# A change to a kernel

A Trainium2 kernel in raw Bass. Each change is traced through the code before it is run; then its result is given, and at the end why.

## The inputs

From the reference program:

~~~python
D_MODEL = 1024
BATCH = 1
SEQ = 512
DEPTH = 1
GDN_HEADS = 8
GDN_DK = 128
GDN_DV = 128
SSD_HEADS = 16
SSD_HEADDIM = 64
SSD_GROUPS = 2
SSD_STATE = 128
CONV_K = 4
CHUNK = 64
D_FF = 2816
FFN_CONV_K = 3
EPS = 1e-6
GDN_QK = GDN_HEADS * GDN_DK
GDN_V = GDN_HEADS * GDN_DV
SSD_D = SSD_HEADS * SSD_HEADDIM
SSD_BC = SSD_GROUPS * SSD_STATE
SSD_HPG = SSD_HEADS // SSD_GROUPS
MIX_WIDTH = GDN_V + SSD_D
GDN_CONV_CH = 2 * GDN_QK + GDN_V
SSD_CONV_CH = SSD_D + 2 * SSD_BC
IN_SPLITS = (GDN_QK, GDN_QK, GDN_V, GDN_V, GDN_HEADS, GDN_HEADS,
             SSD_D, SSD_D, SSD_BC, SSD_BC, SSD_HEADS)
D_IN_PROJ = sum(IN_SPLITS)
DEPTH_2 = 2
Q_BLOCK = 128
NORM_EPS = 1e-6
SB_HEADS = 8
SB_HEAD_DIM = 64
SB_WIDTH = SB_HEADS * SB_HEAD_DIM
POOL_WINDOWS = (2, 4, 8, 16)
POOL_GROUPS = len(POOL_WINDOWS)
POOL_WIDTH = D_MODEL - SB_WIDTH
POOL_GROUP_DIM = POOL_WIDTH // POOL_GROUPS
EVEN_IN_WIDTH = 3 * SB_WIDTH + POOL_WIDTH
EVEN_MIX_WIDTH = SB_WIDTH + POOL_WIDTH
GLA_HEADS = 4
def setup_inputs(seed=0):
    out = dict(first_inputs(seed))
    for name, value in second_inputs(seed + 1).items():
        if name != "x":
            out[name + "_2"] = value
    return out
def setup_inputs(seed=0):
    import zlib
    import numpy as np
    out = dict(_drawn_inputs(seed))
    spreads = {}
    factors = {'ffn_conv_b': 2.775,
     'mix_norm_even_2': 5.283,
     'sb_q_gain_2': 8.0,
     'sb_k_gain_2': 8.0,
     'mix_norm_odd_2': 4.386,
     'gla_b_a_2': 26.933,
     'gla_o_gain_2': 23.639,
     'ffn_norm_2': 4.37,
     'ffn_conv_b_2': 8.0}
    for name, (base, spread) in spreads.items():
        noise = np.random.default_rng([zlib.crc32(name.encode()), seed]).standard_normal(out[name].shape)
        drawn = base * np.exp(spread * noise) if base else spread * noise
        out[name] = __import__('jax').numpy.asarray(drawn.astype(out[name].dtype))
    for name, factor in factors.items():
        out[name] = (out[name] * factor).astype(out[name].dtype)
    return out
~~~

## The kernel

This version passes the check below. Parts that the changes do not touch are left out, as marked.

~~~python
from contextlib import ExitStack
import numpy as np
import concourse.bass as bass
from concourse import mybir
F32 = mybir.dt.float32
F32R = mybir.dt.float32r
ALU = mybir.AluOpType
ACT = mybir.ActivationFunctionType
P = 128
S = 512
D = 1024
KD = D // P
# ... lines 13 to 15 left out
TILE = 4 * S
LINE = 128
RAW = 4
SPLIT = 2
# ... lines 20 to 22 left out
class Columns:
    def __init__(self):
        self.start, self.n = {}, 0
    def add(self, name, n):
# ... lines 27 to 37 left out
def program(nc, x_in, w8, w11, par_in, cst_in, small_in, out, plan):
    cols = columns()
    ctx = ExitStack()
    with ctx:
# ... lines 42 to 48 left out
        HH = fixed("HH", [P, KD * S], F32R)
        HL = fixed("HL", [P, KD * S], F32R)
# ... lines 51 to 57 left out
        FREE = (top[0] + LINE - 1) // LINE * LINE
        TMP = (nc.sbuf_usable_end - 6 * TILE) // LINE * LINE
        def place(name, n, offset, dt=F32):
            assert offset >= FREE and offset + 4 * n <= nc.sbuf_usable_end, name
            return nc.alloc_sbuf_tensor_at(name, [P, n], dt, offset=offset)
        ident, ones, upper, lower, halves = (cst[:, k * P:(k + 1) * P] for k in range(5))
        neg_lower, neg_ones, hidden = (cst[:, k * P:(k + 1) * P] for k in range(12, 15))
        level = [cst[:, (5 + k) * P:(6 + k) * P] for k in range(7)]
        def col(name, k=0, n=1):
            c = cols.start[name] + k
            return par[:, c:c + n]
        def dcol(name, k):
            return par[:, bass.ds(k + cols.start[name], 1)]
        def tile(t, k):
            return t[:, k * S:(k + 1) * S]
        def dtile(t, k):
            return t[:, bass.ds(k * S, S)]
        sq = [place(f"sq{j}", S, TMP + j * TILE) for j in range(2)]
# ... lines 76 to 87 left out
        acc = [ctx.enter_context(nc.psum_tensor(f"acc{j}", [P, S], F32)) for j in range(2)]
        bank = [ctx.enter_context(nc.psum_tensor(f"bank{j}", [P, S], F32)) for j in range(2, 8)]
        ss = bank[0]
        sems = {}
        def sem(name):
            if name not in sems:
                sems[name] = ctx.enter_context(nc.semaphore(name))
            return sems[name]
# ... lines 96 to 131 left out
        def split_lo(dve, u, i, per, kt, first=None, behind=SPLIT):
            hi, lo = (whi[u % SPLIT], wlo[u % SPLIT]) if first is None else first
# ... lines 134 to 151 left out
        def fan(pe, c, hi, lo, ready, after=None):
# ... lines 153 to 166 left out
        def multiply(pe, u, t, i, per, per_t, kt, hi, lo, start=True, stop=True, ready=None, part=None, c=None):
# ... lines 168 to 235 left out
        def squares_pool(pool, c, buffers, total):
            for k in range(1, KD - 1):
                pool.wait_ge(sq_ready, c["sq"] + k + 1)
                if k > 1:
                    pool.wait_ge(sq_added, c["add"] + k - 1)
                nc.gpsimd.tensor_tensor(total[:, :], total[:, :], buffers[k % 2][:, :], ALU.add).then_inc(sq_added, 1)
        def squares_pe(pe, c, total):
            pe.wait_ge(sq_added, c["add"] + KD - 2)
            nc.tensor.matmul(ss[:, :], ones, total[:, :], start=True, stop=False).then_inc(sq_summed, 1)
        def last_square_pe(pe, c, buffers):
            pe.wait_ge(sq_ready, c["sq"] + KD)
# ... lines 247 to 252 left out
        def later_low(dve, c, gain, k):
            dve.wait_ge(hh_ready, c["hh"] + k + 1)
            nc.vector.scalar_tensor_tensor(out=tile(HL, k), in0=tile(X, k), scalar=col(gain[0], gain[1] + k),
                                           in1=tile(HH, k).bitcast(F32), op0=ALU.mult,
                                           op1=ALU.subtract).then_inc(h_ready, 1)
        def later_pool(pool, c):
            for k in range(1, POOLED):
                pool.wait_ge(sq_ready, c["sq"] + k + 1)
                if k > 1:
                    pool.wait_ge(sq_added, c["add"] + k - 1)
                nc.gpsimd.tensor_tensor(tile(squares, 0), tile(squares, 0), tile(squares, k), ALU.add).then_inc(sq_added, 1)
        def later_pe(pe, c, k0=POOLED, k1=KD):
            for k in range(k0, k1):
                pe.wait_ge(sq_ready, c["sq"] + k + 1)
# ... lines 267 to 269 left out
            pe.wait_ge(sq_added, c["add"] + POOLED - 1)
            nc.tensor.matmul(ss[:, :], ones, tile(squares, 0), start=False, stop=True).then_inc(sq_summed, 1)
        def scale(dve, c, j, i=None, per=0, u=None):
# ... lines 273 to 277 left out
        def norm_pool(pool, c, hi=HH, lo=HL):
            for k in range(KD):
                pool.wait_ge(hh_ready, c["hh"] + k + 1)
                nc.gpsimd.tensor_tensor(tile(lo, k), hn[k % 2][:, :], tile(hi, k).bitcast(F32),
                                        ALU.subtract).then_inc(h_ready, 1)
# ... lines 283 to 285 left out
        def post_dve(dve, c, y, gain, later, later_gain):
            dve.wait_ge(rms_ready, c["rms"] + 1)
            for k in range(KD + 1):
# ... lines 289 to 295 left out
                if k < KD:
                    dve.wait_ge(hn_ready, c["hn"] + k + 1)
                    nc.vector.tensor_tensor(tile(X, k), tile(X, k), hn[k % 2][:, :], ALU.add).then_inc(x_ready, 1)
# ... lines 299 to 306 left out
        def up_act(act, c):
            u0, t0, p0 = c["u"], c["t"], c["pair"]
            def body(g, i):
                def n(base, per):
                    return at(base + per * g, i, per)
                for j in range(4):
# ... lines 313 to 322 left out
                    nc.scalar.activation(taps[j][:, :], a[:, :], ACT.Identity, scale=w(2), bias=w(3)).then_inc(tap_ready, 1)
                    if g == 0 and j == 1 and c["fan"] == 2:
                        split_hi(act, u0 + 4, None, 0, KD)
                    if j % 2:
# ... lines 327 to 331 left out
                        nc.scalar.activation(o, taps[j - 1][:, :], ACT.Copy).then_inc(fh_ready, 1)
            groups(act, KF // 2, body, 2)
        def up_dve(dve, c):
            u0, t0 = c["u"], c["t"]
            def body(g, i):
                def n(base, per):
                    return at(base + per * g, i, per)
                for j in range(4):
# ... lines 340 to 346 left out
                    nc.vector.scalar_tensor_tensor(out=taps[j][:, 1:S], in0=a[:, 0:S - 1], scalar=w(1),
                                                   in1=taps[j][:, 1:S], op0=ALU.mult,
                                                   op1=ALU.add).then_inc(conv_step, 1)
                    dve.wait_ge(conv_step, n(c["conv"] + j + 1, 4))
                    nc.vector.scalar_tensor_tensor(out=taps[j][:, 2:S], in0=a[:, 0:S - 2], scalar=w(0),
                                                   in1=taps[j][:, 2:S], op0=ALU.mult,
                                                   op1=ALU.add).then_inc(acc_read, 1)
            groups(dve, KF // 2, body, 2)
        def up_pool(pool, c):
            t0, p0 = c["t"], c["pair"]
            def body(g, i):
                def n(base, per):
                    return at(base + per * g, i, per)
                for b in range(2):
# ... lines 361 to 367 left out
                    nc.gpsimd.tensor_tensor(o, taps[2 * b][:, :], h.bitcast(F32), ALU.subtract).then_inc(f_ready, 1)
# ... lines 369 to 386 left out
        def back_pe(pe, c, kt, units, hi, lo, ready, square=False, first=None):
# ... lines 388 to 422 left out
        def back_dve(dve, c, kt, units, kt_next, dst=None, ahead=None):
            per = 4 // units
            def body(g, i):
                for j in range(4):
                    if (j + 1) % units == 0:
                        t, k = c["t"] + per * g + j // units, at(per * g + j // units, i, per)
                        x, y = (tile if i is None else dtile)(X, k), dst and (tile if i is None else dtile)(dst, k)
                        dve.wait_ge(unit_done, at(c["u"] + 4 * g + j + 1, i, 4))
                        if dst:
                            dve.wait_ge(sq_ready, at(c["sq"] + per * g + j // units + 1, i, per))
                            nc.vector.tensor_copy(y, acc[t % 2][:, :]).then_inc(acc_read, 1)
                        else:
                            nc.vector.tensor_tensor(x, x, acc[t % 2][:, :], ALU.add).then_inc(acc_read, 1)
# ... lines 436 to 445 left out
        GH, GC, CH = 4, 8, 64
        off = [FREE]
        def scratch(name, tiles):
            t = place(name, tiles * S, off[0])
            off[0] += tiles * TILE
            assert off[0] <= TMP
# ... lines 452 to 455 left out
        gla_decay = place("gla_decay", GH * GC, FREE + 43 * TILE)
        gla_abs, gla_min, gla_cum, gla_exp0, gla_exp1 = (place(n, S, TMP + k * TILE) for k, n in
                                                         enumerate(("gla_abs", "gla_min", "gla_cum", "gla_exp0", "gla_exp1")))
        gla_exp = [gla_exp0, gla_exp1]
        gla_sq = [place(f"gla_sq{j}", S, FREE + j * TILE) for j in range(2)]
        gla_rs = [place(f"gla_rs{j}", S, FREE + (2 + j) * TILE) for j in range(4)]
        PH, PL = place("PH", KD * S, FREE + 8 * TILE, F32R), place("PL", KD * S, FREE + 34 * TILE, F32R)
# ... lines 463 to 468 left out
        def gla_act(act, c):
            u0, t0 = c["u"], c["t"]
            def read(j, out, func=ACT.Copy, scale=1.0, rows=P):
# ... lines 472 to 475 left out
                nc.scalar.activation(out, accum(c, j)[0:rows, :], func, scale=scale).then_inc(acc_read, 1)
                if j == 1:
                    split_hi(act, u0 + 4, None, 0, KD)
            def head_rms(h):
                act.wait_ge(g_sum, 2 * h + 2)
                nc.scalar.activation(gla_rs[h][:, :], bank[h][:, :], ACT.Ln, scale=1 / 256, bias=col("eps")).then_inc(g_ln, 1)
                act.wait_ge(g_ln, h + 1)
                nc.scalar.activation(gla_rs[h][:, :], gla_rs[h][:, :], ACT.Exp, scale=-0.5).then_inc(g_rs, 1)
            def gates(h):
                act.wait_ge(g_diff, h + 1)
                nc.scalar.activation(gla_exp[h % 2][:, :], gla_exp[h % 2][:, :], ACT.Exp,
                                     scale=1 / 16).then_inc(g_exp, 1)
                nc.scalar.activation(gla_decay[:, h * GC:(h + 1) * GC], gla_cum[:, CH - 1:S:CH], ACT.Exp,
                                     scale=1 / 16).then_inc(g_exp, 1)
            log_exp(act)
            read(0, gla_low[0:16, :], rows=16)
            for h in range(GH):
# ... lines 493 to 496 left out
                nc.scalar.activation(gla_abs[:, :], bank[h % 2][:, :], ACT.Abs, bias=col("gla_b", h)).then_inc(g_abs, 1)
                act.wait_ge(g_abs, h + 1)
                nc.scalar.activation(gla_abs[:, :], gla_abs[:, :], ACT.Exp, scale=-1.0).then_inc(g_soft, 1)
                act.wait_ge(g_soft, 2 * h + 1)
                nc.scalar.activation(gla_abs[:, :], gla_abs[:, :], ACT.Ln, bias=1.0).then_inc(g_soft, 1)
# ... lines 502 to 507 left out
            for h in range(GH):
                read(Q0 + h, tile(gla_q, h), scale=P ** -0.5)
# ... lines 510 to 516 left out
            for j in range(2 * GH):
                if j >= 2:
                    act.wait_ge(g_sum, j - 1)
                nc.scalar.activation(gla_sq[j % 2][:, :], tile(gla_o, j), ACT.Square).then_inc(g_sq, 1)
# ... lines 521 to 524 left out
        def gla_o_act(act, n):
            act.wait_ge(g_odone, n + 1)
            nc.scalar.activation(gla_o[:, :].rearrange("p (j t) -> p j t", t=S)[:, :, n * CH:(n + 1) * CH],
                                 bank[4 + n % 2][:, :].rearrange("p (j t) -> p j t", t=CH), ACT.Copy).then_inc(g_ocopied, 1)
        def split_high(act, c):
            for k in range(KD):
                act.wait_ge(hn_ready, c["hn"] + k + 1)
                nc.scalar.activation(tile(PH, k), hn[k % 2][:, :], ACT.Copy).then_inc(hh_ready, 1)
        def gla_dve(dve, c):
            u0, t0 = c["u"], c["t"]
            def lo(j):
                scale(dve, c, j)
                if j >= 2:
                    split_lo(dve, u0 + j + 2, None, 0, KD)
# ... lines 539 to 542 left out
            lo(0)
            dve.wait_ge(g_reset, 2)
            for h in range(GH):
                lo(K0 + h)
                b = bank[h % 2]
                dve.wait_ge(g_abs, h + 1)
                nc.vector.tensor_scalar(gla_min[:, :], b[:, :], col("gla_b", h), 0.0, ALU.add, ALU.min).then_inc(g_step, 1)
                dve.wait_ge(g_soft, 2 * h + 2)
                dve.wait_ge(g_step, 3 * h + 1)
                nc.vector.tensor_tensor(gla_min[:, :], gla_min[:, :], gla_abs[:, :], ALU.subtract).then_inc(g_step, 1)
# ... lines 553 to 555 left out
                nc.vector.tensor_tensor_scan(gla_cum[:, :], tile(gla_reset, 0), gla_min[:, :], 0.0, ALU.mult,
                                             ALU.add).then_inc(g_step, 1)
                dve.wait_ge(g_step, 3 * h + 3)
                cum = gla_cum[:, :].rearrange("p (n t) -> p n t", t=CH)
                nc.vector.tensor_tensor(gla_exp[h % 2][:, :].rearrange("p (n t) -> p n t", t=CH),
                                        cum[:, :, CH - 1:CH].to_broadcast([P, GC, CH]), cum,
                                        ALU.subtract).then_inc(g_diff, 1)
                if h:
                    kdec(h - 1)
            for j in range(2 * GH):
                lo(V0 + j)
# ... lines 567 to 569 left out
            for h in range(GH):
                lo(Q0 + h)
# ... lines 572 to 575 left out
            for n in range(GC):
                lo(R0 + n)
                for h in range(GH):
# ... lines 579 to 586 left out
                    else:
                        dve.wait_ge(g_state, 4 * (n - 1) + h + 1)
                        nc.vector.scalar_tensor_tensor(out=new, in0=old, scalar=gla_decay[:, h * GC + n:h * GC + n + 1],
                                                       in1=kv, op0=ALU.mult, op1=ALU.add).then_inc(g_state, 1)
            for k in range(KD):
                dve.wait_ge(g_rs, k // 2 + 1)
                nc.vector.scalar_tensor_tensor(out=tile(gla_o, k), in0=tile(gla_o, k), scalar=col("gla_gain", k % 2),
# ... lines 594 to 612 left out
        def gla_pe(pe, c):
            u0, t0 = c["u"], c["t"]
            def mult(j):
                multiply(pe, u0 + j, t0 + j, None, 0, 0, KD, HH, HL, c=c)
# ... lines 617 to 655 left out
            for n in range(GC):
                mult(R0 + n)
                if n % 2 == 0:
# ... lines 659 to 662 left out
                    for h in range(GH):
                        for m in range(2):
                            lo = CH * m
                            last = nc.tensor.matmul(bank[2 * m + h // 2][:, (h % 2) * 256:(h % 2 + 1) * 256],
                                                    gla_ktok[lo:lo + CH, h * S + (n // 2) * P:h * S + (n // 2 + 1) * P],
                                                    gla_vtok[lo:lo + CH, (n // 2) * D + h * 256:(n // 2) * D + (h + 1) * 256],
# ... lines 669 to 677 left out
        off[0] = FREE
        NP, HD = 4, 64
        MH = place("MH", KD * S, off[0], F32R)
        ML = place("ML", KD * S, off[0] + KD * TILE, F32R)
        off[0] += 2 * KD * TILE
        sb_sp, sb_w, sb_vtok, sb_xb = (scratch(n, 4) for n in ("sb_sp", "sb_w", "sb_vtok", "sb_xb"))
        sb_raw, sb_qn, sb_kn, sb_win = (scratch(n, 2) for n in ("sb_raw", "sb_qn", "sb_kn", "sb_win"))
        sb_vf, sb_pooled = sb_w, sb_sp
        b_vturned, b_vcopied, b_win, b_count, b_pooled, b_pool = (sem("sb_" + n) for n in (
            "v_turned", "v_copied", "window_step", "counted", "pooled", "pool_projected"))
        b_sq, b_sum, b_ln, b_rs, b_n = (sem("sb_" + n) for n in ("sq_ready", "sum_done", "ln_ready", "rs_ready", "qk_normed"))
        b_z, b_abs, b_soft, b_sp, b_arg, b_w, b_o = (sem("sb_" + n) for n in (
            "z_done", "act_step", "log_ready", "softplus_ready", "arg_done", "weights_ready", "o_done"))
# ... lines 691 to 708 stand in the diff
                act.wait_ge(unit_done, u0 + j + 1)
                if j >= 3:
                    split_hi(act, u0 + j + 2, None, 0, KD)
                if turned:
                    act.wait_ge(b_vturned, turned)
                act.wait_ge(scaled, c["scaled"] + j + 1)
                nc.scalar.activation(out, accum(c, j)[:, :], ACT.Copy).then_inc(acc_read, 1)
            def high(k):
                act.wait_ge(hn_ready, c["hn"] + k + 1)
                nc.scalar.activation(tile(MH, k), hn[k % 2][:, :], ACT.Copy).then_inc(hh_ready, 1)
            def read_qk(m):
                if m >= 2:
                    act.wait_ge(b_n, m - 1)
                if m == 0:
# ... lines 723 to 741 stand in the diff
            for j in range(4):
                read(4 + j, tile(sb_xb, j))
            log_exp(act)
            read_qk(0)
            rms_qk(0)
            high(0)
            high(1)
            read_qk(1)
# ... lines 750 to 779 stand in the diff
            def lo(j):
                scale(dve, c, j)
                if j >= 3:
                    split_lo(dve, u0 + j + 2, None, 0, KD)
            def turned(j):
                dve.wait_ge(b_vturned, j + 1)
                nc.vector.tensor_copy(sb_vtok[:, :].rearrange("p (c v) -> p c v", c=4)[:, :, j * P:(j + 1) * P],
                                      bank[j % 2][:, :].rearrange("p (c v) -> p c v", c=4)).then_inc(b_vcopied, 1)
            def to_hn(k, wait, src, scalar):
                dve.wait_ge(*wait)
                if k >= 2:
                    dve.wait_ge(h_ready, c["h"] + k - 1)
                nc.vector.tensor_scalar(hn[k % 2][:, :], src, scalar, None, ALU.mult).then_inc(hn_ready, 1)
            def pooled(g):
                dve.wait_ge(b_win, 2 * (g + 1) + g * (g + 1))
                w, win = 2 << g, tile(sb_win, g % 2)
                nc.vector.tensor_tensor(win[:, 0:16], win[:, 0:16], col("pool_count", 16 * g, 16), ALU.mult).then_inc(b_count, 1)
                dve.wait_ge(b_count, g + 1)
                if g >= 2:
                    dve.wait_ge(b_pool, g - 1)
                nc.vector.scalar_tensor_tensor(out=tile(sb_pooled, g % 2), in0=win, scalar=1.0 / w, in1=tile(sb_xb, g),
                                               op0=ALU.mult, op1=ALU.subtract).then_inc(b_pooled, 1)
            def normed(m):
# ... lines 803 to 809 stand in the diff
            for j in range(3):
                lo(j)
            turned(0)
            lo(3)
            turned(1)
            turned(2)
            for j in range(4):
                lo(4 + j)
                turned(3) if j == 0 else None
                if j:
                    pooled(j - 1)
                if j >= 2:
                    to_hn(j - 2, (b_pool, j - 1), bank[2 + j % 2][:, :], col("pool_scale", j - 2))
            dve.wait_ge(b_gain, 1)
            lo(8)
            pooled(3)
            normed(0)
            to_hn(2, (b_pool, 3), bank[2][:, :], col("pool_scale", 2))
# ... lines 828 to 856 stand in the diff
            for g in range(4):
                src, win = tile(sb_xb, g), tile(sb_win, g % 2)
                pool.wait_ge(acc_read, c["t"] + 4 + g + 1)
                for d in range(g + 1):
                    sh, dst = 1 << d, win if (g - d) % 2 == 0 else tile(sb_raw, 0)
                    if g >= 2 and d <= 1:
                        pool.wait_ge(b_pooled, g - 1)
                    if step:
                        pool.wait_ge(b_win, step)
                    nc.gpsimd.tensor_copy(dst[:, 0:sh], src[:, 0:sh]).then_inc(b_win, 1)
                    nc.gpsimd.tensor_tensor(dst[:, sh:S], src[:, sh:S], src[:, 0:S - sh], ALU.add).then_inc(b_win, 1)
                    src, step = dst, step + 2
            nc.gpsimd.tensor_copy(sb_cr[:, 0:P], ident).then_inc(b_const, 1)
            nc.gpsimd.tensor_copy(sb_cr[:, P:4 * P], cst[:, 12 * P:15 * P]).then_inc(b_const, 1)
            def low(k):
                pool.wait_ge(hh_ready, c["hh"] + k + 1)
                nc.gpsimd.tensor_tensor(tile(ML, k), hn[k % 2][:, :], tile(MH, k).bitcast(F32),
# ... lines 874 to 885 stand in the diff
            def mult(j):
                multiply(pe, u0 + j, t0 + j, None, 0, 0, KD, HH, HL, c=c)
            pe.wait_ge(small_loaded, 16)
            def project_pool(g):
                pe.wait_ge(b_pooled, g + 1)
                if g >= 2:
                    pe.wait_ge(hn_ready, c["hn"] + g - 1)
                nc.tensor.matmul(bank[2 + g % 2][:, :], small[:, S + g * P:S + (g + 1) * P], tile(sb_pooled, g % 2),
# ... lines 894 to 933 stand in the diff
                if i:
                    pe.wait_ge(hn_ready, c["hn"] + 4 + i)
                for kb in range(4):
# ... lines 937 to 944 stand in the diff
                if j >= 2:
                    pe.wait_ge(b_vcopied, j - 1)
                turn(pe, bank[j % 2], tile(sb_vf, j % 2)).then_inc(b_vturned, 1)
            first_units(pe, c)
            mult(3)
            turn_v(0)
            for j in range(4):
                mult(4 + j)
                if j == 0:
                    turn_v(1)
                    turn_v(2)
                if j == 1:
                    turn_v(3)
                if j >= 2:
                    project_pool(j - 2)
            mult(8)
            project_pool(2)
            mult(9)
            sum_qk(0)
# ... lines 964 to 979 stand in the diff
        def scratch1(name, n, dt=F32):
            t = place(name, n * S, off[0], dt)
            off[0] += n * TILE
            assert off[0] <= FREE + 32 * TILE
            return t
        O = place("O", 8 * S, FREE + 32 * TILE)
        DL = place("DL", 8 * S, FREE + 32 * TILE, F32R)
        DH = place("DH", 8 * S, FREE + 40 * TILE, F32R)
        Y1 = place("Y1", 8 * S, FREE + 24 * TILE)
        sq1 = [place(f"sq1_{j}", S, FREE + (20 + j) * TILE) for j in range(2)]
        tab0 = FREE + 48 * TILE
        t_soft, t_ld, t_exp, t_nbe, t_beta, t_neg, t_sum, t_negsum = (place(n, k, tab0 + 4 * o) for n, k, o in (
# ... lines 992 to 994 left out
        l_tab, l_arg, l_soft = (place("l_" + n, S, FREE + k * TILE) for k, n in enumerate(("tab", "arg", "soft")))
# ... lines 996 to 1003 left out
        def head_of(table, cols_, base, h):
            v = table[:, base:base + NC * cols_].rearrange("p (c n) -> p c n", c=NC)
            return v[:, :, h:h + 1].to_broadcast([P, NC, P])
        def head_col(table, k, h):
            return table[:, k + h:k + h + 1]
        a_steps, a_pe, a_dve = sem("tables_act"), sem("tables_pe"), sem("tables_dve")
        def tables_in_act(act, c):
            act.wait_ge(unit_done, c["u"] + 1)
            split_hi(act, c["u"] + 2, None, 0, KD)
            nc.scalar.activation(l_tab[0:32, :], acc[c["t"] % 2][0:32, :], ACT.Copy).then_inc(acc_read, 1)
        def tables_act(act):
            nc.scalar.activation(t_neg[:, :], col("rows", 24, 24), ACT.Exp).then_inc(a_steps, 1)
            act.wait_ge(a_dve, 2)
            nc.scalar.activation(l_soft[:, 0:128], l_arg[:, 0:128], ACT.Abs).then_inc(a_steps, 1)
            act.wait_ge(a_steps, 2)
            nc.scalar.activation(l_soft[:, 0:128], l_soft[:, 0:128], ACT.Exp, scale=-1.0).then_inc(a_steps, 1)
            act.wait_ge(a_steps, 3)
            nc.scalar.activation(l_soft[:, 0:128], l_soft[:, 0:128], ACT.Ln, bias=1.0).then_inc(a_steps, 1)
        def beta_act(act):
            act.wait_ge(a_dve, 3)
            beta = t_beta[:, :].rearrange("p (c n) -> p c n", c=NC)
            nc.scalar.activation(beta, by_chunk(t_soft)[:, :, 0:8], ACT.Exp, scale=-1.0).then_inc(a_steps, 1)
        def sums_exp_act(act):
            act.wait_ge(a_pe, 4)
            nc.scalar.activation(t_exp[:, :], bank[1][:, 0:288], ACT.Exp).then_inc(a_steps, 1)
            sums = bank[1][:, 0:96].rearrange("p (c n) -> p c n", c=NC)[:, :, 0:8]
            for table, sign in ((t_sum, 1.0), (t_negsum, -1.0)):
                nc.scalar.activation(table[:, :].rearrange("p (c n) -> p c n", c=NC), sums, ACT.Copy,
                                     scale=sign).then_inc(a_steps, 1)
        def tables_dve(dve):
# ... lines 1034 to 1036 left out
            nc.vector.tensor_tensor(arg[:, :, 8:32], ps[:, :, 8:32],
                                    col("rows", 0, 24).unsqueeze(1).to_broadcast([P, NC, 24]), ALU.add).then_inc(a_dve, 1)
        def softplus_dve(dve):
            dve.wait_ge(a_steps, 4)
            dve.wait_ge(a_dve, 2)
            nc.vector.scalar_tensor_tensor(out=t_soft[:, :], in0=l_arg[:, 0:128], scalar=0.0, in1=l_soft[:, 0:128],
                                           op0=ALU.max, op1=ALU.add).then_inc(a_dve, 1)
# ... lines 1044 to 1063 left out
        def at_tile(name, k, n=1):
            return place(name, n * S, FREE + k * TILE)
        c_tap, c_step, c_silu = sem("l_tap_ready"), sem("l_conv_step"), sem("l_silu_ready")
        def tap_act(act, c, cv):
            nc.scalar.activation(cv.out, acc[(c["t"] + cv.unit) % 2][:, :], ACT.Identity, scale=par[:, cv.col + 3:cv.col + 4],
                                 bias=par[:, cv.col + 4:cv.col + 5]).then_inc(c_tap, 1)
        def tap_dve(dve, c, cv, b):
            a, o = acc[(c["t"] + cv.unit) % 2], cv.out
# ... lines 1072 to 1075 left out
            nc.vector.scalar_tensor_tensor(out=o[:, b:S], in0=a[:, 0:S - b], scalar=par[:, cv.col + 3 - b:cv.col + 4 - b],
                                           in1=o[:, b:S], op0=ALU.mult, op1=ALU.add
                                           ).then_inc(acc_read if b == 3 else c_step, 1)
        class Conv:
            def __init__(self, out, unit, col0, m):
                self.out, self.unit, self.col, self.m = out, unit, col0, m
# ... lines 1082 to 1090 left out
        l_ors = place("l_ors", S, tab0 + (664 * 4 + LINE - 1) // LINE * LINE)
# ... lines 1092 to 1126 left out
        def prep_act(act, c):
            u0, t0 = c["u"], c["t"]
            def rms(p, i):
# ... lines 1130 to 1133 left out
                nc.scalar.activation(l_rs[k][:, :], bank[k][:, :], ACT.Ln, bias=col("eps")).then_inc(s_step, 1)
                act.wait_ge(s_step, 8 * p + i + 3)
                nc.scalar.activation(l_rs[k][:, :], l_rs[k][:, :], ACT.Exp, scale=-0.5).then_inc(s_rs, 1)
# ... lines 1137 to 1141 left out
            for h in range(1, NH + 1):
# ... lines 1143 to 1153 left out
                for k, conv in enumerate((conv_q, conv_k)):
# ... lines 1155 to 1157 left out
                    nc.scalar.activation(l_sq[k][:, :], conv[p % 2][:, :], ACT.Square).then_inc(s_sq, 1)
# ... lines 1159 to 1172 left out
                for k in range(NC):
                    nc.scalar.activation(chunk(l_e, k), chunk(bank[2], k), ACT.Abs,
                                         bias=head_col(t_negsum, 8 * k, p)).then_inc(s_step, 1)
                act.wait_ge(s_step, 8 * p + 8)
                nc.scalar.activation(l_e[:, :], l_e[:, :], ACT.Exp, scale=-1.0).then_inc(s_e, 1)
                if p:
                    act.wait_ge(g_qd, p)
                nc.scalar.activation(l_eg[:, :], bank[2][:, :], ACT.Exp).then_inc(s_egb, 1)
# ... lines 1181 to 1193 left out
        def inverse_dve(dve, batch, j0, j1):
            n, rows, base = 16 * FIRST_BATCH, slice(0, 16 * FIRST_BATCH), 63 * batch
# ... lines 1196 to 1200 left out
            for j in range(j0, j1):
# ... lines 1202 to 1208 left out
                nc.vector.tensor_tensor(x[:, j + 1:32, 0:j + 1], x[:, j + 1:32, 0:j + 1], t, ALU.subtract).then_inc(c_inv, 1)
# ... lines 1210 to 1304 left out
        def yt_act(act, h, l):
# ... lines 1306 to 1312 left out
            nc.scalar.activation(l_yt[:, :], bank[4][:, :], ACT.Copy).then_inc(s_yt, 1)
        def z_act(act, c, h):
# ... lines 1315 to 1321 left out
            nc.scalar.activation(l_z[h % 2][:, :], acc[(c["t"] + 18 + 2 * h) % 2][:, :], ACT.Silu).then_inc(acc_read, 1)
# ... lines 1323 to 1328 left out
        def o_rms_act(act, h):
            act.wait_ge(p_osum, h + 1)
            nc.scalar.activation(l_ors[:, :], bank[3][:, :], ACT.Ln, scale=1.0 / P, bias=col("eps")).then_inc(s_oln, 1)
            act.wait_ge(s_oln, h + 1)
            nc.scalar.activation(l_ors[:, :], l_ors[:, :], ACT.Exp, scale=-0.5).then_inc(s_ors, 1)
        def heads_act(act, c):
            u0 = c["u"]
            def vn(h, k):
# ... lines 1337 to 1339 left out
                nc.scalar.activation(l_vn[k % 2], bank[0][:, P:2 * P], ACT.Copy).then_inc(s_vn, 1)
# ... lines 1341 to 1345 left out
            for h in range(NH):
# ... lines 1347 to 1379 left out
                nc.scalar.activation(l_t[:, :], bank[1 + h % 2][:, :], ACT.Square).then_inc(s_sqo, 1)
# ... lines 1381 to 1393 left out
        def heads_dve(dve, c):
# ... lines 1395 to 1416 left out
            def state(h, k):
# ... lines 1418 to 1420 left out
                else:
                    dve.wait_ge(c_st, 3 * h + k)
                    nc.vector.scalar_tensor_tensor(out=l_state, in0=l_state, scalar=head_col(t_exp, 96 + 24 * k, h),
                                                   in1=bank[0][:, 2 * P:3 * P], op0=ALU.mult, op1=ALU.add).then_inc(c_st, 1)
            def rest(h, k):
                dve.wait_ge(p_p1, 3 * h + k)
                nc.vector.scalar_tensor_tensor(out=l_r, in0=bank[0][:, 0:P], scalar=head_col(t_nbe, 8 * k, h),
                                               in1=chunk(l_vb, k), op0=ALU.mult, op1=ALU.add).then_inc(c_r, 1)
            def normed(h):
                dve.wait_ge(s_ors, h + 1)
                nc.vector.scalar_tensor_tensor(out=l_t[:, :], in0=bank[1 + h % 2][:, :], scalar=col("gdn_norm"), in1=l_ors[:, :],
                                               op0=ALU.mult, op1=ALU.mult).then_inc(c_t, 1)
# ... lines 1433 to 1510 left out
        def heads_pe(pe, c):
            def unit(n, part):
                multiply(pe, c["u"] + n, c["t"] + n, None, 0, 0, KD, HH, HL, part=part)
            def blocks(out, lhs, rhs, l, odd):
# ... lines 1515 to 1713 left out
        def rest_act(act, c, k):
# ... lines 1715 to 1717 left out
            if REST[k][1]:
                w = cols.start["ssd_conv"] + 5 * REST[k][1]
                nc.scalar.activation(REST[k][0][:, :], acc[t % 2][:, :], ACT.Identity, scale=par[:, w + 3:w + 4],
                                     bias=par[:, w + 4:w + 5]).then_inc(c_tap, 1)
# ... lines 1722 to 1741 left out
        def rest_pe(pe, c, k, part=None):
            u, t, _ = unit_counts(c, k)
            multiply(pe, u, t, None, 0, 0, KD, HH, HL, part=part)
        def ssd_act(act, c):
# ... lines 1746 to 1791 left out
            def high(g):
                for k in range(4):
                    act.wait_ge(d_o, 4 * g + k + 1)
                    nc.scalar.activation(tile(HH, 4 * g + k), sd_x[g][k], ACT.Copy).then_inc(hh_ready, 1)
# ... lines 1796 to 1803 left out
        def ssd_dve(dve, c):
# ... lines 1805 to 1865 left out
            def normed(g):
                dve.wait_ge(d_rs, g + 1)
                for k in range(4):
                    nc.vector.scalar_tensor_tensor(out=sd_x[g][k], in0=sd_x[g][k],
                                                   scalar=col("ssd_norm", 4 * g + k), in1=sd_t[:, :], op0=ALU.mult,
                                                   op1=ALU.mult).then_inc(d_o, 1)
# ... lines 1872 to 1885 left out
            def low(g):
                for k in range(4 * g, 4 * g + 4):
                    dve.wait_ge(hh_ready, c["hh"] + 8 + k + 1)
                    nc.vector.tensor_tensor(tile(HL, k), sd_x[g][k % 4], tile(HH, k).bitcast(F32), ALU.subtract).then_inc(h_ready, 1)
# ... lines 1890 to 2029 left out
        def mix_pe(pe, c):
            for m, (k, h) in enumerate(MIX):
# ... lines 2032 to 2035 left out
                hi, lo = ((DH, DL), (HH, HL))[h]
# ... lines 2037 to 2080 left out
        for at_, (kind, arg) in enumerate(plan):
# ... lines 2082 to 2140 left out
        block = ctx.enter_context(nc.Block())
# ... lines 2142 to 2286 left out
def kernel(**a):
# ... lines 2288 to 2328 left out
    q, k, v, r, low = np.split(a["w_in_odd_2"], [S, 2 * S, 2 * S + D, 2 * S + 2 * D], axis=1)
# ... lines 2330 to 2344 left out
~~~

## The check

Each version is built for the chip and then run in the instruction-level simulator with its race detector on. The run must end, and the outputs must be finite and agree with the reference within bounds. A version can fail by a data race, a semaphore race, a deadlock, NaN or inf, wrong values, a read of memory that it has not written, or a refusal by the build. The simulator fills memory that was never written with NaN and refuses most reads of bytes that still belong to an earlier tile.

## Change 1, to the kernel above

~~~diff
--- before.py
+++ after.py
@@ -691,18 +691,40 @@
         b_gain = sem("sb_gain_scaled")
         sb_qgain = place("sb_qgain", 1, TMP - 32)
         sb_rs, sb_ln = scratch("sb_rs", 1), scratch("sb_ln", 1)
-        b_const, b_hi, b_hi0, b_lo = (sem("sb_" + n) for n in ("constants_ready", "high_ready", "high0_ready", "low_ready"))
+        b_const, b_hi, b_bound, b_lo = (sem("sb_" + n) for n in ("constants_ready", "high_ready", "bounded_ready", "low_ready"))
         off[0] += TILE
         sb_cr = place("sb_cr", S, off[0] - TILE, F32R)
         ident_r, neg_lower_r, neg_ones_r, hidden_r = (sb_cr[:, k * P:(k + 1) * P] for k in range(4))
         off[0] += TILE
         assert off[0] <= TMP
-        win0 = FREE + 38 * TILE
-        sb_hi = [place("sb_hi0", S, win0, F32R), place("sb_hi1", S, win0 + TILE, F32R), place("sb_hi2", S, off[0] - TILE, F32R)]
-        sb_lo = place("sb_lo", 4 * S, FREE + 16 * TILE, F32R)
-        sb_weights = [sb_w, sb_xb]
+        sb_f, sb_r = (place(n, 28 * S, FREE + 16 * TILE, dt) for n, dt in (("sb_f", F32), ("sb_r", F32R)))
+        SP_AT = {(0, 0): (0, 0), (0, 1): (1, 128), (0, 2): (2, 256), (0, 3): (1, 0),
+                 (1, 0): (3, 0), (1, 1): (4, 128), (1, 2): (2, 0), (1, 3): (4, 0)}
+        W_AT = {(0, 0): (5, 0), (0, 1): (6, 128), (0, 2): (7, 256), (0, 3): (6, 0),
+                (1, 0): (12, 0), (1, 1): (13, 128), (1, 2): (7, 0), (1, 3): (13, 0)}
+        HI_AT = {(0, 0): (14, 0), (0, 1): (15, 128), (0, 2): (22, 256), (1, 0): (23, 0), (1, 1): (27, 128), (1, 2): (22, 0)}
+        Z_AT = {(0, 0): (0, 0), (0, 1): (1, 128), (0, 2): (2, 256), (0, 3): (1, 0),
+                (1, 0): (3, 0), (1, 1): (5, 128), (1, 2): (2, 0), (1, 3): (5, 0)}
+        LINEAR = 20.0
+        def queries(at_, kb, q):
+            return slice(at_[1] + (q - kb) * P, at_[1] + (4 - kb) * P)
+        def of_block(t, table, b, q=None):
+            return tile(t, table[b][0])[:, queries(table[b], b[1], b[1] if q is None else q)]
+        def z_of(b, q=None):
+            return bank[Z_AT[b][0]][:, queries(Z_AT[b], b[1], b[1] if q is None else q)]
+        SCORED = [(0, 3), (1, 3), (0, 1), (1, 1), (0, 2), (1, 0), (0, 0), (1, 2)]
+        BLOCKS = [(0, 3), (0, 1), (0, 0), (0, 2), (1, 2), (1, 3), (1, 1), (1, 0)]
+        PARTED = [b for b in BLOCKS if b[1] < 3]
+        SUMMED = [(0, 3), (0, 1), (0, 0), (1, 3), (0, 2), (1, 2), (1, 1), (1, 0)]
+        WEIGHED = [(0, 3), (0, 1), (0, 0), (0, 2), (1, 2), (1, 3), (1, 1), (1, 0)]
+        def place_in(order, block):
+            return order.index(block) + 1
+        def bank_in(order, block):
+            return max(place_in(order, b) for b in order if Z_AT[b][0] == Z_AT[block][0])
         def span(kb):
             return slice(kb * P, S)
+        def qk_sum(c, m):
+            return bank[5] if m < 2 else acc[(c["t"] + 8 + m) % 2]
         def sb_act(act, c):
             u0, t0 = c["u"], c["t"]
             def read(j, out, turned=0):
@@ -723,19 +745,16 @@
                     act.wait_ge(b_win, 20)
                 read(8 + m, tile(sb_raw, m % 2))
                 act.wait_ge(acc_read, t0 + 8 + m + 1)
-                if m:
-                    act.wait_ge(b_sum, m)
-                nc.scalar.activation(sq[0][:, :], tile(sb_raw, m % 2), ACT.Square).then_inc(b_sq, 1)
+                if m >= 2:
+                    act.wait_ge(b_sum, m - 1)
+                nc.scalar.activation(sq[m % 2][:, :], tile(sb_raw, m % 2), ACT.Square).then_inc(b_sq, 1)
             def rms_qk(m):
                 act.wait_ge(b_sum, m + 1)
                 if m:
                     act.wait_ge(b_n, m)
-                nc.scalar.activation(sb_ln[:, :], bank[5][:, :], ACT.Ln, scale=1 / HD, bias=col("eps")).then_inc(b_ln, 1)
+                nc.scalar.activation(sb_ln[:, :], qk_sum(c, m)[:, :], ACT.Ln, scale=1 / HD, bias=col("eps")).then_inc(b_ln, 1)
                 act.wait_ge(b_ln, m + 1)
                 nc.scalar.activation(sb_rs[:, :], sb_ln[:, :], ACT.Exp, scale=-0.5).then_inc(b_rs, 1)
-            def high0(h):
-                act.wait_ge(b_sp, 4 * h + 4)
-                nc.scalar.activation(sb_hi[0][:, :], tile(sb_sp, 0), ACT.Copy).then_inc(b_hi0, 1)
             nc.scalar.activation(sb_qgain[:, :], col("sb_gain"), ACT.Copy, scale=HD ** -0.5).then_inc(b_gain, 1)
             for j in range(4):
                 read(j, tile(sb_vf, j % 2), j - 1 if j >= 2 else 0)
@@ -750,30 +769,34 @@
             rms_qk(1)
             high(2)
             high(3)
-            for h in range(2 * NP):
-                for kb in (3, 2, 1, 0):
-                    step = 8 * h + 2 * (3 - kb)
-                    a = tile(sb_sp, kb)[:, span(kb)]
-                    act.wait_ge(b_z, 4 * h + 4 - kb)
-                    nc.scalar.activation(a, bank[kb][:, span(kb)], ACT.Abs).then_inc(b_abs, 1)
-                    act.wait_ge(b_abs, step + 1)
-                    nc.scalar.activation(a, a, ACT.Exp, scale=-1.0).then_inc(b_abs, 1)
-                    act.wait_ge(b_abs, step + 2)
+            def logs(i, blocks):
+                for b in blocks:
+                    a, n = of_block(sb_f, SP_AT, b), 8 * i + place_in(BLOCKS, b)
+                    act.wait_ge(b_bound, n)
+                    nc.scalar.activation(a, a, ACT.Exp).then_inc(b_abs, 1)
+                    act.wait_ge(b_abs, n)
                     nc.scalar.activation(a, a, ACT.Ln, bias=1.0).then_inc(b_soft, 1)
-                if h < 6:
-                    read_qk(2 + h)
-                    high0(h)
-                for kb in (3, 2, 1, 0):
-                    if kb == 0 and h < 6:
-                        rms_qk(2 + h)
-                    act.wait_ge(b_arg, 4 * h + 4 - kb)
-                    if h >= 2:
-                        act.wait_ge(b_o, h // 2)
-                    nc.scalar.activation(tile(sb_weights[h % 2], kb)[:, span(kb)], bank[kb][:, span(kb)], ACT.Exp).then_inc(b_w, 1)
-                    if kb == 3 and h >= 6:
-                        high0(h)
-                if h % 2 == 0 and h:
-                    high(4 + h // 2 - 1)
+            def weights(i, blocks):
+                for b in blocks:
+                    act.wait_ge(b_arg, 8 * i + bank_in(SUMMED, b))
+                    if i:
+                        act.wait_ge(b_o, i)
+                    nc.scalar.activation(of_block(sb_f, W_AT, b), z_of(b), ACT.Exp).then_inc(b_w, 1)
+            for i in range(NP):
+                more = i < NP - 1
+                logs(i, BLOCKS)
+                if more:
+                    read_qk(2 + 2 * i)
+                    read_qk(3 + 2 * i)
+                weights(i, WEIGHED[0:3])
+                if more:
+                    rms_qk(2 + 2 * i)
+                if i:
+                    high(4 + i - 1)
+                weights(i, WEIGHED[3:5])
+                if more:
+                    rms_qk(3 + 2 * i)
+                weights(i, WEIGHED[5:8])
             high(7)
         def sb_dve(dve, c):
             u0, t0 = c["u"], c["t"]
@@ -803,7 +826,7 @@
                 dve.wait_ge(b_rs, m + 1)
                 dst = tile((sb_qn, sb_kn)[m % 2], m // 2 % 2)
                 if m >= 4:
-                    dve.wait_ge(b_arg, 8 * (m // 2 - 1))
+                    dve.wait_ge(b_z, 8 * (m // 2 - 1))
                 gain = sb_qgain[:, 0:1] if m % 2 == 0 else col("sb_gain", 1)
                 nc.vector.scalar_tensor_tensor(out=dst, in0=tile(sb_raw, m % 2), scalar=gain,
                                                in1=sb_rs[:, :], op0=ALU.mult, op1=ALU.mult).then_inc(b_n, 1)
@@ -828,29 +851,47 @@
             lo(9)
             normed(1)
             to_hn(3, (b_pool, 4), bank[3][:, :], col("pool_scale", 3))
-            def softplus(h, kb):
-                a = tile(sb_sp, kb)[:, span(kb)]
-                dve.wait_ge(b_soft, 4 * h + 4 - kb)
-                nc.vector.scalar_tensor_tensor(out=a, in0=bank[kb][:, span(kb)], scalar=0.0, in1=a,
-                                               op0=ALU.max, op1=ALU.add).then_inc(b_sp, 1)
-            def low(h, kb):
-                dve.wait_ge(*((b_hi, 2 * h + 3 - kb) if kb else (b_hi0, h + 1)))
-                nc.vector.tensor_tensor(tile(sb_lo, kb)[:, span(kb)], tile(sb_sp, kb)[:, span(kb)],
-                                        sb_hi[kb][:, span(kb)].bitcast(F32), ALU.subtract).then_inc(b_lo, 1)
-            for h in range(2 * NP):
-                softplus(h, 3)
-                softplus(h, 2)
-                softplus(h, 1)
-                low(h, 2)
-                softplus(h, 0)
-                low(h, 1)
-                if h < 6:
-                    lo(10 + h)
-                low(h, 0)
-                if h % 2 == 0 and h:
-                    to_hn(4 + h // 2 - 1, (b_o, h // 2), bank[4][:, :], 1.0)
-                if h < 6:
-                    normed(2 + h)
+            def bounded(i, b):
+                dve.wait_ge(b_z, 8 * i + bank_in(SCORED, b))
+                nc.vector.tensor_scalar(of_block(sb_f, SP_AT, b), z_of(b), LINEAR, None, ALU.min).then_inc(b_bound, 1)
+            def softplus(i, b):
+                a = of_block(sb_f, SP_AT, b)
+                dve.wait_ge(b_soft, 8 * i + place_in(BLOCKS, b))
+                nc.vector.tensor_tensor(a, z_of(b), a, ALU.max).then_inc(b_sp, 1)
+            def low(i, b):
+                dve.wait_ge(b_hi, 6 * i + place_in(PARTED, b))
+                nc.vector.tensor_tensor(of_block(sb_r, SP_AT, b), of_block(sb_f, SP_AT, b), of_block(sb_f, HI_AT, b),
+                                        ALU.subtract).then_inc(b_lo, 1)
+            for i in range(NP):
+                for b in BLOCKS[0:3]:
+                    bounded(i, b)
+                softplus(i, (0, 3))
+                bounded(i, (0, 2))
+                softplus(i, (0, 1))
+                bounded(i, (1, 2))
+                low(i, (0, 1))
+                softplus(i, (0, 0))
+                bounded(i, (1, 3))
+                low(i, (0, 0))
+                softplus(i, (0, 2))
+                bounded(i, (1, 1))
+                low(i, (0, 2))
+                bounded(i, (1, 0))
+                softplus(i, (1, 2))
+                softplus(i, (1, 3))
+                low(i, (1, 2))
+                softplus(i, (1, 1))
+                softplus(i, (1, 0))
+                low(i, (1, 1))
+                if i < NP - 1:
+                    lo(10 + 2 * i)
+                low(i, (1, 0))
+                if i:
+                    to_hn(4 + i - 1, (b_o, i), bank[4][:, :], 1.0)
+                if i < NP - 1:
+                    lo(11 + 2 * i)
+                    normed(2 + 2 * i)
+                    normed(3 + 2 * i)
             to_hn(7, (b_o, NP), bank[4][:, :], 1.0)
         def sb_pool(pool, c):
             step = 0
@@ -874,12 +915,12 @@
                                         ALU.subtract).then_inc(h_ready, 1)
             for k in range(4):
                 low(k)
-            for h in range(2 * NP):
-                for kb in (2, 1):
-                    pool.wait_ge(b_sp, 4 * h + 4 - kb)
-                    nc.gpsimd.tensor_copy(sb_hi[kb][:, span(kb)], tile(sb_sp, kb)[:, span(kb)]).then_inc(b_hi, 1)
-                if h % 2 == 0 and h:
-                    low(4 + h // 2 - 1)
+            for i in range(NP):
+                for b in PARTED:
+                    pool.wait_ge(b_sp, 8 * i + place_in(BLOCKS, b))
+                    nc.gpsimd.tensor_copy(of_block(sb_r, HI_AT, b), of_block(sb_f, SP_AT, b)).then_inc(b_hi, 1)
+                if i:
+                    low(4 + i - 1)
             low(KD - 1)
         def sb_pe(pe, c):
             u0, t0 = c["u"], c["t"]
@@ -894,40 +935,41 @@
                                  start=True, stop=True).then_inc(b_pool, 1)
             def sum_qk(m):
                 pe.wait_ge(b_sq, m + 1)
-                if m:
+                if m == 1:
                     pe.wait_ge(b_ln, m)
-                nc.tensor.matmul(bank[5][:, :], halves, sq[0][:, :], start=True, stop=True).then_inc(b_sum, 1)
-            def scores(h):
-                i, r = h // 2, slice(HD * (h % 2), HD * (h % 2) + HD)
-                if h % 2 == 0:
-                    pe.wait_ge(b_n, 2 * i + 2)
-                if h == 0:
+                nc.tensor.matmul(qk_sum(c, m)[:, :], halves, sq[m % 2][:, :], start=True, stop=True).then_inc(b_sum, 1)
+            def scores(i):
+                pe.wait_ge(b_n, 2 * i + 2)
+                if i == 0:
                     pe.wait_ge(hn_ready, c["hn"] + 4)
-                for kb in (3, 2, 1, 0):
-                    if h:
-                        pe.wait_ge(b_w, 4 * h - kb)
-                    nc.tensor.matmul(bank[kb][:, span(kb)], tile(sb_kn, i % 2)[r, kb * P:(kb + 1) * P],
-                                     tile(sb_qn, i % 2)[r, span(kb)], start=True, stop=False, skip_group_check=True)
-                    nc.tensor.matmul(bank[kb][:, kb * P:(kb + 1) * P], ident_r, hidden_r, start=False, stop=True,
-                                     skip_group_check=True).then_inc(b_z, 1)
-            def sums(h):
-                for kb in (3, 2, 1, 0):
-                    if kb == 0 and h < 6:
-                        sum_qk(2 + h)
-                    if kb == 3:
-                        pe.wait_ge(b_sp, 4 * h + 1)
-                    else:
-                        pe.wait_ge(b_lo, 3 * h + 3 - kb)
+                for n in range(0, 8, 2):
+                    for b in SCORED[n:n + 2]:
+                        j, kb = b
+                        r = slice(HD * j, HD * j + HD)
+                        if i:
+                            pe.wait_ge(b_w, 8 * (i - 1) + bank_in(WEIGHED, b))
+                        if b == (1, 2):
+                            pe.wait_ge(b_z, 8 * i + place_in(SCORED, (0, 2)))
+                        nc.tensor.matmul(z_of(b), tile(sb_kn, i % 2)[r, kb * P:(kb + 1) * P], tile(sb_qn, i % 2)[r, span(kb)],
+                                         start=True, stop=False, skip_group_check=True)
+                    for b in SCORED[n:n + 2]:
+                        nc.tensor.matmul(z_of(b)[:, 0:P], ident_r, hidden_r, start=False, stop=True,
+                                         skip_group_check=True).then_inc(b_z, 1)
+            def sums(i, blocks):
+                for b in blocks:
+                    j, kb = b
+                    pe.wait_ge(b_sp, 8 * i + max(place_in(BLOCKS, (j, 3)), bank_in(BLOCKS, b)))
+                    if kb < 3:
+                        pe.wait_ge(b_lo, 6 * i + max(place_in(PARTED, (j, jb)) for jb in range(kb, 3)))
                     for jb in range(kb, 4):
                         if jb == 3:
-                            last = nc.tensor.matmul(bank[kb][:, span(jb)], neg_lower if kb == 3 else neg_ones,
-                                                    tile(sb_sp, jb)[:, span(jb)], start=False, stop=True, skip_group_check=True)
+                            last = nc.tensor.matmul(z_of(b, jb), neg_lower if kb == 3 else neg_ones, of_block(sb_f, SP_AT, (j, jb)),
+                                                    start=False, stop=True, skip_group_check=True)
                         else:
                             m = neg_lower_r if jb == kb else neg_ones_r
-                            nc.tensor.matmul(bank[kb][:, span(jb)], m, sb_hi[jb][:, span(jb)], start=False, stop=False,
-                                             skip_group_check=True)
-                            nc.tensor.matmul(bank[kb][:, span(jb)], m, tile(sb_lo, jb)[:, span(jb)], start=False, stop=False,
-                                             skip_group_check=True)
+                            for part, table in ((sb_r, HI_AT), (sb_r, SP_AT)):
+                                nc.tensor.matmul(z_of(b, jb), m, of_block(part, table, (j, jb)), start=False, stop=False,
+                                                 skip_group_check=True)
                     last.then_inc(b_arg, 1)
             def values(i):
                 pe.wait_ge(b_w, 8 * i + 8)
@@ -937,8 +979,7 @@
                     for j in range(2):
                         h, r = 2 * i + j, slice(HD * j, HD * j + HD)
                         last = nc.tensor.matmul(bank[4][r, span(kb)], sb_vtok[:, kb * S + h * HD:kb * S + (h + 1) * HD],
-                                                tile(sb_weights[j], kb)[:, span(kb)], start=kb == 0, stop=kb == 3,
-                                                skip_group_check=True)
+                                                of_block(sb_f, W_AT, (j, kb)), start=kb == 0, stop=kb == 3, skip_group_check=True)
                 last.then_inc(b_o, 1)
             def turn_v(j):
                 pe.wait_ge(acc_read, t0 + j + 1)
@@ -964,16 +1005,24 @@
             project_pool(3)
             mult(10)
             sum_qk(1)
-            for h in range(2 * NP):
-                if h == 0:
-                    pe.wait_ge(b_vcopied, 4)
-                    pe.wait_ge(b_const, 2)
-                scores(h)
-                if h and h % 2 == 0:
-                    values(h // 2 - 1)
-                if h < 5:
-                    mult(11 + h)
-                sums(h)
+            pe.wait_ge(b_vcopied, 4)
+            pe.wait_ge(b_const, 2)
+            def later_unit(u):
+                if u < 16:
+                    if u >= 12:
+                        pe.wait_ge(b_ln, u - 9)
+                    mult(u)
+            for i in range(NP):
+                scores(i)
+                later_unit(11 + 2 * i)
+                if i:
+                    values(i - 1)
+                sums(i, SUMMED[0:3])
+                if i < NP - 1:
+                    sum_qk(2 + 2 * i)
+                    sum_qk(3 + 2 * i)
+                sums(i, SUMMED[3:8])
+                later_unit(12 + 2 * i)
             values(NP - 1)
         NC, NH = S // P, 8
         off[0] = FREE
~~~

### Trace

1. Hunks in order.
 - Placement: `b_hi0` becomes `b_bound`. `sb_f` and `sb_r` alias 28 tiles from FREE+16, with tables SP_AT, W_AT, HI_AT (SBUF) and Z_AT (PSUM).
 - ACT: `sq[m % 2]`, `qk_sum`, and `logs`/`weights` over two heads at a time.
 - DVE: the `normed` wait moves to `b_z`; new `bounded`, `softplus`, `low`.
 - Pool: copies go over PARTED.
 - PE: `scores(i)`, `sums(i, blocks)`, `values`, `later_unit`.

2. SBUF map. From FREE+16, relative tiles are: sb_sp 0-3, sb_w 4-7, sb_vtok 8-11, sb_xb 12-15, sb_raw 16-17, sb_qn 18-19, sb_kn 20-21, sb_win 22-23, sb_rs 24, sb_ln 25, sb_cr 26, and 27 for the old third high tile.
 SP uses 0-4, W uses 5, 6, 7, 12, 13, HI uses 14, 15, 22, 23, 27. None touches vtok, raw, qn, kn or cr. Tile 27 ends at FREE+44, inside `assert off[0] <= TMP`.
 Within shared tiles: (0,3) takes columns 0-127 and (0,1) takes 128-511 of tile 1; (1,2) takes 0-255 and (0,2) takes 256-511 of tile 2. No overlap.

3. Do the old contents still have readers? Tiles 0-1 were sb_pooled, read by `project_pool`; DVE passes `to_hn(3, (b_pool, 4), ...)` before `bounded(0, ...)`. Tile 4 was sb_vf slot 0, and `turned(3)` precedes on DVE. Tiles 22-23 were sb_win, last read in `pooled(3)`; Pool reaches them after `b_sp`, and `normed(0)` and more stand between, while the `b_pool` 4 wait covers `b_pooled`. Closed.

4. Do the counts match the orders? DVE issues bounded and softplus as (0,3),(0,1),(0,0),(0,2),(1,2),(1,3),(1,1),(1,0), which is BLOCKS. Lows run (0,1),(0,0),(0,2),(1,2),(1,1),(1,0), which is PARTED, as Pool does. ACT exps run in WEIGHED order. `b_z` counts SCORED and `b_arg` counts SUMMED. All agree; trip i adds 8, or 6 for `b_hi` and `b_lo`.

5. Bank conflicts. Bank 1 holds (0,3) and (0,1): `bounded` waits for b_z 3, `sums` (0,3) waits for b_sp 2, `weights` waits for b_arg 2, and the next `scores` waits for b_w 2. Bank 5 uses 4, 7, 7, 7; bank 2 uses 8, 5, 6, 5. Each takes the larger place through `bank_in`, so no reader meets a writer. Heads 0 and 1 use different row tiles, and the one close pair in bank 2 has `if b == (1, 2): pe.wait_ge(b_z, ...)`. No conflict is found.

6. `qk_sum`: bank[5] for m<2; its last Ln is covered by `b_n` 2 before scores(0). m=2 writes acc[(t+10)%2] after `b_sq` 3, hence after unit 10 was read. Unit 12 takes the same acc after `b_ln` 3 (u-9). m=3 and unit 13 pair with `b_ln` 4, and units 14 and 15 with 5 and 6. Squares in two buffers reuse slot m%2 after `b_sum` m-1. Closed.

7. Can it hang? Trip 0: PE scores, unit 11, sums[0:3] (needs lows 1-3), then waits for b_sq 3. ACT finishes logs(0), then read(10) waits for `scaled`, given by DVE's `lo(10)` after low (1,1); read(11) gets `lo(11)`. DVE's lows need Pool and ACT, and through `b_z` PE's scores, but not PE's sums. ACT's first three weights need b_arg 2, 2, 3, which are met; rms 2, then weights needing 6, from sums[3:8]. Unit 12 follows with b_ln 3 available.
 Trip 1: `values(0)` needs b_w 8 and comes before sums(1); weights(1) need b_o 1; `high(4)` needs hn_ready from `to_hn(4)`, which precedes `lo(13)`. Trip 3 makes no qk units, and `u < 16` drops 16 and above. No cycle appears. The hidden parts of `multiply`, `scale` and `split_lo` cannot be checked.

8. Buffer reuse over trips: bounded(i+1) writes SP after b_z of scores(i+1), queued behind sums(i); matmuls complete in program order on PE. W tiles wait for `b_o` i. qn/kn slots: normed(4) waits for b_z 8, the end of scores(0). These are sound. New operands are legal: the DVE `max` has one PSUM input, and Pool touches SBUF only.

9. Written-bits. The scores leave a group open to be added onto later by `sums` with `start=False`. Which start flags fall in one bank? Trip 0, pair n=0: (0,3) writes bank[1] columns 0-127 with `start=True`, then adds `hidden_r`. Pair n=2: (0,1) writes bank[1] columns 128-511, again `start=True`.
 The Trainium skill's PSUM page states that a first matmul clears the written bits, not the data, over the whole 2 KiB bank in the quadrants it writes. Both outputs span 128 partitions, so all four quadrants are hit. After (0,1)'s start, columns 0-127 keep z but their bits are clear.

10. Does anything set those bits again before the sums? (0,1)'s hidden matmul covers only `z_of(b)[:, 0:P]`, columns 128-255. DVE only reads. So they stay clear. `sums` (0,3) then issues one matmul, neg_lower times softplus, with `start=False`. With bits clear it overwrites: bank[1] 0-127 holds -sum instead of z-sum, and the hidden mask is gone too.

11. The same for the other sharers: (1,1) in bank[5] clears (1,3); (1,2) in bank[2], placed after (0,2), clears columns 256-511. For (0,2), the first high part overwrites z; the later parts add to it. Banks 0 and 3 have one block each and stay right. `skip_group_check=True` silences a check on open groups.
 The old code had one kb per bank with one start each time, so the fault is new.

12. Consequence: `weights` takes Exp of -sum for (0,3), (1,3) and (0,2). `bounded` and `softplus` still read the true z, since data survive, so softplus is right and non-negative; the exponent is at most about zero and stays finite. Masked queries on the diagonal blocks now get real weight and unmasked ones lose exp(z), in every pair of heads. No NaN arises; `values` carries the error into bank[4] and on to the outputs.

13. Weighing: orders, counts, aliasing and bank waits close. The one fault is the second `start=True` in banks 1, 5 and 2 between a block's score and its sums, which holds on every schedule because PE issues in order. The forecast is finite but wrong values; the doubt left is whether the simulator clears the whole bank as the chip does.

Verdict before the run: it gives wrong values (chance of passing: 25 in 100).

### Result

The version read memory that it had not written, or went out of bounds.

~~~text
RuntimeError: Attempt to read data for sbuf tensor sb_f_126 (id: 83) accessed memory that's potentially conflicting with
  - sb_r_127 (line 62, 
~~~

## Trying a fix

The message, cut after `sb_r_127 (line 62,`, refuses a read through `sb_f_126` of bytes that `sb_r_127` holds. `sb_f` and `sb_r` are two tensors on the same 28 tiles. Pool writes the high part as `of_block(sb_r, HI_AT, b)`; after `b_hi`, `low` reads those bytes as `of_block(sb_f, HI_AT, b)`. The change's new `low` set this off; the old one read its writer's tensor with `.bitcast(F32)`. A repair must put that read under the name of its last writer, here `sb_r`. Moving Pool's write to `sb_f` would only break the matmuls, which read `sb_r`. The other printed reads use their last writer's name. The fault found in steps 9 to 11 holds too: the second `start=True` in banks 1, 5 and 2 clears an open block's bits, so that start must go.

~~~diff
--- before.py
+++ after.py
@@ -861,5 +861,5 @@
             def low(i, b):
                 dve.wait_ge(b_hi, 6 * i + place_in(PARTED, b))
-                nc.vector.tensor_tensor(of_block(sb_r, SP_AT, b), of_block(sb_f, SP_AT, b), of_block(sb_f, HI_AT, b),
+                nc.vector.tensor_tensor(of_block(sb_r, SP_AT, b), of_block(sb_f, SP_AT, b), of_block(sb_r, HI_AT, b).bitcast(F32),
                                         ALU.subtract).then_inc(b_lo, 1)
             for i in range(NP):
@@ -952,5 +952,5 @@
                             pe.wait_ge(b_z, 8 * i + place_in(SCORED, (0, 2)))
                         nc.tensor.matmul(z_of(b), tile(sb_kn, i % 2)[r, kb * P:(kb + 1) * P], tile(sb_qn, i % 2)[r, span(kb)],
-                                         start=True, stop=False, skip_group_check=True)
+                                         start=b not in ((0, 1), (1, 1), (1, 2)), stop=False, skip_group_check=True)
                     for b in SCORED[n:n + 2]:
                         nc.tensor.matmul(z_of(b)[:, 0:P], ident_r, hidden_r, start=False, stop=True,
~~~

`low` now reads the high part under the tensor that wrote it, and the bitcast keeps the float32 operand. In each shared bank the first block clears all bits; the second finds its own columns clear, overwrites them and leaves the first block open for `sums`. The new risk is a simulator that clears only the written columns: the second block would then add to old data. A further alias refusal or a fault in left-out lines is possible but less likely than a pass. Chance of passing: 77 in 100.

The patched version passed the check.

The run confirms that the patched version meets no refused read and gives values within bounds; it was not run on a chip. The `low` hunk only changes the name of a read, so it quiets the check while the program does the same. The `start` hunk changes what PE does and cures the second fault by the PSUM rule, but no run tested it alone. No overlap or part of the change is given up.

## Why change 1 failed

The rule that decides comes from the check: most reads under a name whose bytes another tensor wrote last are refused, and this read of `low` is one of them. Before the change, each high part was written and read through its own `sb_hi` tensor, with `.bitcast(F32)` for the F32 view. The message names no instruction; `low` follows from the printed code.

The second fault has its rule in the Trainium skill's PSUM page, as step 9 states. A matmul without that flag overwrites where the bit is clear and adds where it is set. The second block of a bank therefore needs no `start=True` of its own. The old code was protected by one block per bank.

On a chip the first read is harmless by the code: name and view add no instruction, and `b_hi` orders the read after the copy. Only the checker objects to it. The repeated start is different: by that page a chip would compute wrong sums.

The trace in hindsight. Step 2 mapped tiles by number and closed on "No overlap", and step 8 passed the new operands as "legal" by engine and memory. Neither asked under which of two aliased names each byte was last written, though the check stated refusal of bytes belonging to an earlier tile. The line placing `sb_f, sb_r` together, Pool's `of_block(sb_r, HI_AT, b)` and DVE's `of_block(sb_f, HI_AT, b)` showed the mismatch. It also comes first: `low` runs in trip 0, before any output is compared. Step 13 counted aliasing among what closes and called the repeated `start=True` the one fault; both statements were false, and the forecast of wrong values followed from them.

Steps 9 to 11 hold: they found a second fault that the refused read hid. The patched version does not have it, since `start=b not in ((0, 1), (1, 1), (1, 2))` leaves those blocks to overwrite on bits already cleared. What the repeated start would have given alone was not run.

To carry over. When a change lays two tensors over the same bytes, list for each read the name that last wrote those bytes, and read them through the writer's name, with a bitcast where the dtype differs. When it opens two groups at once on disjoint columns of one PSUM bank and the same quadrants, let only the first matmul issued there carry the start flag.
